# A change to a kernel

A Trainium2 kernel in raw Bass. Each change is traced through the code before it is run; then its result is given, and at the end why.

## The inputs

From the reference program:

~~~python
D_MODEL = 1024
BATCH = 1
SEQ = 512
DEPTH = 1
D_MIX = D_MODEL
N_GROUPS = 4
GROUP = D_MIX // N_GROUPS
HEAD_DIM = 64
LRU_BLOCKS = GROUP // HEAD_DIM
LRU_BLOCK_DIM = GROUP // LRU_BLOCKS
LRU_CONV = 4
LRU_C = 8.0
SC_CONV = 3
FOX_HEADS = GROUP // HEAD_DIM
NSA_HEADS = GROUP // HEAD_DIM
CMP_LEN = 32
CMP_STRIDE = 16
CMP_HIDDEN = 128
SLC_BLOCK = 64
SLC_TOPK = 16
WINDOW = 512
Q_BLOCK = 128
REL_BUCKETS = 32
REL_MAX_DIST = 128
D_FF = ((8 * D_MODEL // 3 + 255) // 256) * 256
NEG_INF = -1e30
BIG = 1e30
RMS_EPS = 1e-6
C_LRU_X = 0
C_LRU_G = C_LRU_X + GROUP
C_SC_B = C_LRU_G + GROUP
C_SC_C = C_SC_B + GROUP
C_SC_X = C_SC_C + GROUP
C_FOX_Q = C_SC_X + GROUP
C_FOX_K = C_FOX_Q + GROUP
C_FOX_V = C_FOX_K + GROUP
C_FOX_F = C_FOX_V + GROUP
C_NSA_Q = C_FOX_F + FOX_HEADS
C_NSA_KV = C_NSA_Q + GROUP
C_NSA_G = C_NSA_KV + 6 * HEAD_DIM
N_IN = C_NSA_G + 3 * NSA_HEADS
DEPTH_2 = 2
GRID_W = 64
CTX_LEN = 256
N_AB_LAYERS = (DEPTH_2 + 1) // 2
N_C_LAYERS = DEPTH_2 // 2
def setup_inputs(seed=0):
    out = dict(first_inputs(seed))
    for name, value in second_inputs(seed + 1).items():
        if name != "x":
            out[name + "_2"] = value
    return out
def setup_inputs(seed=0):
    import zlib
    import numpy as np
    out = dict(_drawn_inputs(seed))
    spreads = {}
    factors = {'lru_b_gates': 5.811,
     'fox_qk_norm': 3.736,
     'nsa_qk_norm': 3.867,
     'nsa_gate_bias': 8.0,
     'norm_ffn': 3.215,
     'norm1_g_2': 3.195,
     'rw_w2_2': 5.145,
     'rw_ln_w_2': 24.126,
     'rw_ln_b_2': 55.111,
     'mla_g_qa_2': 8.0,
     'mla_w_q_up_2': 2.976,
     'mla_g_kva_2': 6.112,
     'mla_g_q_2': 8.0,
     'mla_g_k_2': 8.0,
     'gqa_g_q_2': 8.0,
     'gqa_g_k_2': 8.0,
     'norm2_g_2': 3.938,
     'rw_k_k_2': 4.29,
     'router_b_2': 4.476}
    for name, (base, spread) in spreads.items():
        noise = np.random.default_rng([zlib.crc32(name.encode()), seed]).standard_normal(out[name].shape)
        drawn = base * np.exp(spread * noise) if base else spread * noise
        out[name] = jnp.asarray(drawn.astype(out[name].dtype))
    for name, factor in factors.items():
        out[name] = (out[name] * factor).astype(out[name].dtype)
    return out
~~~

## The kernel

This version passes the check below. Parts that the changes do not touch are left out, as marked.

~~~python
from contextlib import ExitStack, nullcontext
import numpy as np
import concourse.bass as bass
from concourse import mybir
P = 128
F32 = mybir.dt.float32
F32R = mybir.dt.float32r
U32 = mybir.dt.uint32
I32 = mybir.dt.int32
ALU = mybir.AluOpType
ACT = mybir.ActivationFunctionType
AX_X = mybir.AxisListType.X
D = 1024
KT = D // P
SEQ = 512
CTX = 256
ALLTOK = CTX + SEQ
HD = 64
# ... lines 19 to 26 left out
N_CMP = (SEQ - CMP_LEN) // CMP_STRIDE + 1
# ... lines 28 to 36 left out
    def __init__(self, nc, ctx):
        self.nc, self.ctx, self.sems, self.total = nc, ctx, {}, {}
# ... lines 39 to 44 left out
        self.sem(name)
        base = self.total[name]
        self.total[name] += n
        return base
# ... lines 49 to 54 stand in the diff
        self.loads, self.zeros = [], []
        k.stages.append(self)
    def count(self, name, n):
        return self.tally.sem(name), self.tally.claim(name, n)
    def beside(self, loads=(), zeros=()):
        self.loads, self.zeros = list(loads), list(zeros)
        self.arrived = self.count("extra_arrived", 16 * len(self.loads))
    def start_beside(self, pool):
        for dst, src in self.loads:
            pool.dma_start(dst, src).then_inc(self.arrived[0], 16)
        for x in self.zeros:
            self.nc.gpsimd.memset(x, 0.0)
    def wait_loads(self, eng):
        eng.wait_ge(self.arrived[0], self.arrived[1] + 16 * len(self.loads))
# ... lines 69 to 73 left out
    def scalar(self, act):
        pass
# ... lines 76 to 79 left out
def enter(stage, eng, me):
    if stage.k and me not in stage.flows:
        for other in ("tensor", "scalar", "vector", "gpsimd"):
            if other != me:
                eng.wait_ge(stage.tally.sem(other + "_stage_done"), stage.k)
def leave(stage, eng, me):
    eng.drain().then_inc(stage.tally.sem(me + "_stage_done"), 1)
class Ring:
    def __init__(self):
        self.order, self.at = [], 0
    @property
    def n(self):
        return len(self.order)
# ... lines 93 to 106 left out
def segments(tokens):
    return [(0, CTX), (CTX, ALLTOK)] if tokens == ALLTOK else [(CTX, ALLTOK)]
class Norm(Stage):
    REST_BY_POOL = 5
    def __init__(self, k, src, dst, tiles, group, segs, gain, ones, shift=None, parts=None):
        super().__init__(k)
        self.src, self.dst, self.tiles, self.group = src, dst, tiles, group
        self.gain, self.ones, self.shift, self.parts = gain, ones, shift, parts
# ... lines 115 to 119 left out
        self.squares = [self.count(f"norm_squares_{x}", n) for x, n in
                        (("act", tiles - len(self.by_vector)), ("dve", len(self.by_vector)))]
        self.sums, self.roots = self.count("norm_sums", 1), self.count("norm_roots", 1)
        self.inverses, self.spread = self.count("norm_inverses", 1), self.count("norm_spread", 1)
        self.scaled = self.count("norm_scaled", tiles)
        self.ready = self.count("norm_shifted", tiles) if shift is not None else self.scaled
        if parts is not None:
            self.rounded = self.count("operand_rounded", tiles)
            self.rest_dve = self.count("operand_rest_dve", tiles - self.REST_BY_POOL)
# ... lines 129 to 131 left out
    def wait_parts(self, eng, t):
        if t < self.REST_BY_POOL:
            eng.wait_ge(self.rest_pool[0], self.rest_pool[1] + t + 1)
        else:
            eng.wait_ge(self.rest_dve[0], self.rest_dve[1] + t - self.REST_BY_POOL + 1)
# ... lines 137 to 143 left out
    def tensor(self, pe):
# ... lines 145 to 153 left out
        for j in range(len(self.blocks)):
            rows = slice(32 * j, 32 * j + 32)
# ... lines 156 to 158 left out
    def scalar(self, act):
        s_, toks = self.nc.scalar, slice(self.first, self.end)
# ... lines 161 to 167 left out
        s_.activation(self.root(0, n), self.kern.ps[0][0:n, 0:self.width], ACT.Sqrt,
                      bias=self.kern.eps[0:n, 0:1]).then_inc(self.roots[0], 1)
        for t in range(self.tiles):
# ... lines 171 to 177 left out
            if self.parts is not None:
                s_.activation(self.parts[0][:, t, :], self.dst[:, t, toks], ACT.Copy).then_inc(self.rounded[0], 1)
    def rest(self, eng, me, t):
        me.wait_ge(self.rounded[0], self.rounded[1] + t + 1)
        return eng.tensor_tensor(out=self.parts[1][:, t, :], in0=self.dst[:, t, self.first:self.end],
                                 in1=self.parts[0][:, t, :].bitcast(F32), op=ALU.subtract)
    def vector(self, dve):
        v, W, toks = self.nc.vector, self.W, slice(self.first, self.end)
        for t in self.by_vector:
            x = self.src[:, t, toks]
            v.tensor_tensor(out=self.dst[:, t, toks], in0=x, in1=x, op=ALU.mult).then_inc(self.squares[1][0], 1)
# ... lines 189 to 191 left out
        dve.wait_ge(self.roots[0], self.roots[1] + 1)
        v.reciprocal(self.root(0, n), self.root(0, n)).then_inc(self.inverses[0], 1)
        dve.wait_ge(self.spread[0], self.spread[1] + 1)
# ... lines 195 to 201 left out
        if self.parts is not None:
            for t in range(self.REST_BY_POOL, self.tiles):
                self.rest(v, dve, t).then_inc(self.rest_dve[0], 1)
    def gpsimd(self, pool):
        if self.parts is not None:
            for t in range(self.REST_BY_POOL):
                self.rest(self.nc.gpsimd, pool, t).then_inc(self.rest_pool[0], 1)
class Split(Stage):
    def __init__(self, k, src, hi, lo, tiles=KT, behind=None, divided=False):
        super().__init__(k)
        self.src, self.hi, self.lo, self.tiles = src, hi, lo, tiles
        self.behind, self.divided = behind, divided
        if behind is not None:
            self.flows = ("scalar", "vector")
        self.rounded = self.count("operand_rounded", tiles)
        self.rest_dve = self.count("operand_rest_dve", tiles)
    def wait_parts(self, eng, t):
        eng.wait_ge(self.rest_dve[0], self.rest_dve[1] + t + 1)
    def scalar(self, act):
        if self.behind is not None:
            self.behind.wait_values(act)
        if self.ahead is not None:
            self.ahead.first_rounded(act)
        for t in range(self.tiles):
            if self.divided:
                self.behind.wait_divided(act, t)
            self.nc.scalar.activation(self.hi[:, t, :], self.src[:, t, :], ACT.Copy).then_inc(self.rounded[0], 1)
    def vector(self, dve):
        if self.ahead is not None:
            self.ahead.first_rest(dve)
        for t in range(self.tiles):
            dve.wait_ge(self.rounded[0], self.rounded[1] + t + 1)
            self.nc.vector.tensor_tensor(out=self.lo[:, t, :], in0=self.src[:, t, :], in1=self.hi[:, t, :].bitcast(F32),
                                         op=ALU.subtract).then_inc(self.rest_dve[0], 1)
class Project(Stage):
    def __init__(self, k, src, segs, tiles, out, at, gate=None, heads=False, source=None):
        super().__init__(k)
        self.source = source
        if source is not None:
            source.ahead, self.flows = self, ("tensor", "scalar", "vector")
        self.src, self.segs, self.tiles, self.out, self.gate, self.heads = src, segs, tiles, out, gate, heads
        self.items = -(-tiles // 2)
        self.first = k.ring.take(self.items)
        self.w_hi = k.part_r(at, 2, KT, P)
        k.tally.claim("weights_used", self.items)
        self.groups = [(t, s) for t in range(tiles) for s in segs]
        self.rounded, self.split = self.count("tile_rounded", tiles), self.count("tile_split", tiles)
        self.summed = self.count("tile_summed", len(self.groups))
        self.moved = [self.count(f"tile_moved_{e}", (len(self.groups) + 1 - e) // 2) for e in (0, 1)]
    def bank(self, n):
        a, b = self.groups[n][1]
        return self.kern.ps[n % 8][:, 0:b - a]
# ... lines 254 to 273 stand in the diff
            if t == 0 and self.source is not None:
                continue
            if n % len(self.segs) == 0:
                pe.wait_ge(self.split[0], self.split[1] + t + 1)
            if n >= 8:
# ... lines 279 to 287 stand in the diff
                pe.drain().then_inc(self.tally.sem("weights_used"), 1)
    def pieces(self, n):
        t, (a, b) = self.groups[n]
# ... lines 291 to 293 left out
    def round_tile(self, act, t):
# ... lines 295 to 298 left out
        self.nc.scalar.activation(self.w_hi[:, t % 2], self.tile_weights(self.kern.slots, t),
                                  ACT.Copy).then_inc(self.rounded[0], 1)
    def rest_tile(self, dve, t):
        dve.wait_ge(self.rounded[0], self.rounded[1] + t + 1)
        self.nc.vector.tensor_tensor(out=self.tile_weights(self.kern.slots_r, t), in0=self.tile_weights(self.kern.slots, t),
                                     in1=self.w_hi[:, t % 2].bitcast(F32), op=ALU.subtract).then_inc(self.split[0], 1)
    def first_rounded(self, act):
        self.round_tile(act, 0)
        self.round_tile(act, 1)
    def first_rest(self, dve):
        self.rest_tile(dve, 0)
        self.rest_tile(dve, 1)
# ... lines 311 to 339 left out
class TokenProject(Stage):
    def __init__(self, k, src, token_tiles, cols, out, source, split):
        super().__init__(k)
        self.src, self.token_tiles, self.cols, self.out = src, token_tiles, cols, out
        self.source, self.split_src, self.parts = source, split[0], split[1:]
# ... lines 345 to 350 left out
        self.rounded, self.rest_dve = self.count("operand_rounded", KT), self.count("operand_rest_dve", KT)
    def bank(self, n):
        return self.kern.ps[n % 4][:, 0:self.cols[self.groups[n][0]]]
    def wait_parts(self, eng, t):
        eng.wait_ge(self.rest_dve[0], self.rest_dve[1] + t + 1)
# ... lines 356 to 376 left out
    def scalar(self, act):
        for t in range(KT):
            self.source.wait_tile(act, t)
            self.nc.scalar.activation(self.parts[0][:, t, :], self.split_src[:, t, :], ACT.Copy).then_inc(self.rounded[0], 1)
        self.ahead.first_rounded(act)
# ... lines 382 to 391 left out
    def __init__(self, k, src, dst, segs, chunks, gate, source, first=None):
        super().__init__(k)
        self.source, self.flows = source, ("tensor", "scalar", "vector")
        self.src, self.dst, self.segs, self.chunks, self.gate = src, dst, segs, chunks, gate
        self.first = k.ring.take(3 * chunks) if first is None else first
        k.tally.claim("weights_used", 3 * chunks)
        self.rounded, self.split = self.count("weights_rounded", 3 * chunks), self.count("weights_split", 3 * chunks)
# ... lines 399 to 420 left out
        nc, kern, ns = self.nc, self.kern, self.ns
# ... lines 422 to 469 left out
        nc, kern, ns = self.nc, self.kern, self.ns
# ... lines 471 to 499 left out
        nc, kern, ns = self.nc, self.kern, self.ns
# ... lines 501 to 576 left out
    def __init__(self, k, units, d, work, eps=None):
        super().__init__(k)
        self.d = d
        self.eps = k.eps if eps is None else eps
        widths = sorted({x.shape[-1] for x, _ in units})
        self.groups = [[u for u in units if u[0].shape[-1] == w] for w in widths]
        self.units = [(g, j, x, gain) for g, us in enumerate(self.groups) for j, (x, gain) in enumerate(us)]
        self.widths, n = widths, len(units)
        self.sq = [self.count(f"head_squares_{e}", len(range(e, n, 2))) for e in (0, 1)]
        self.sum = self.count("head_sums", n)
        self.root = self.count("head_roots", len(widths))
        self.inv = self.count("head_inverses", len(widths))
        self.hot = self.count("head_onehot", 1)
        self.hi, self.lo = self.count("head_high", len(widths)), self.count("head_low", len(widths))
        self.spread = self.count("head_spread", n)
        self.done = self.count("head_normed", n)
        self.squares = k.part(work, 4, 512)
        self.parts = k.part_r(work + 2048, len(widths), 2, 512)
# ... lines 595 to 604 left out
    def bank(self, n):
        return self.kern.ps[2 + n % 6]
    def scalar(self, act):
        nc, kern = self.nc, self.kern
# ... lines 609 to 622 left out
        kern, d = self.kern, self.d
        for n, (g, j, x, _) in enumerate(self.units):
# ... lines 625 to 630 left out
        for n, (g, j, x, _) in enumerate(self.units):
# ... lines 632 to 644 left out
        v, kern, d = self.nc.vector, self.kern, self.d
        for n, (g, j, x, _) in enumerate(self.units):
# ... lines 647 to 662 left out
    def __init__(self, k, units, ones, d, eps=None):
        super().__init__(k)
        self.units, self.ones, self.d = units, ones, d
        self.eps = k.eps if eps is None else eps
        n = len(units)
        self.sq = self.count("norm_squares_act", n)
# ... lines 669 to 672 left out
        nc, kern, d = self.nc, self.kern, self.d
# ... lines 674 to 688 left out
        kern, d = self.kern, self.d
        for n, (x, _) in enumerate(self.units):
# ... lines 691 to 697 left out
        kern, d = self.kern, self.d
# ... lines 699 to 706 left out
    def __init__(self, k, units, rot_t, cos, sin, d):
        super().__init__(k)
        self.units, self.rot_t, self.cos, self.sin, self.d = units, rot_t, cos, sin, d
        self.rot = self.count("rope_rotated", len(units))
        self.scaled = self.count("rope_scaled", len(units))
        self.done = self.count("rope_done", len(units))
# ... lines 713 to 739 left out
    def __init__(self, k, d, keys, kv_heads, per_kv, q_tiles, q, key, value, out, bias=None, factor=None, add=False, ada=None, ada_at=0):
        super().__init__(k)
        self.ada, self.ada_at = ada, ada_at
        self.d, self.keys, self.hk, self.g, self.nt = d, keys, kv_heads, per_kv, q_tiles
        self.q, self.key, self.value, self.out, self.bias, self.factor, self.add = q, key, value, out, bias, factor, add
# ... lines 745 to 758 left out
        nc, kern = self.nc, self.kern
# ... lines 760 to 805 left out
        nc, kern = self.nc, self.kern
# ... lines 807 to 835 left out
        nc, kern = self.nc, self.kern
# ... lines 837 to 884 left out
        self.units, self.copies, self.needs, self.out, self.groups = units, copies, needs, out, groups
# ... lines 886 to 891 left out
        self.inv_moved, self.spread = self.count("blocks_moved", 1), self.count("head_spread", len(groups))
        keys = max(u[1] for u in units)
# ... lines 894 to 896 left out
        self.sums = k.part(at + 4 * keys, n)
        self.rows = k.part(at + 4 * keys + n, P)
# ... lines 899 to 905 left out
        groups, keys, _ = self.units[u]
        banks = self.kern.psum[:, 2 * (u % 2):2 * (u % 2) + 2, :]
# ... lines 908 to 915 left out
        t_, kern, U = self.nc.tensor, self.kern, len(self.units)
# ... lines 917 to 956 left out
        for g, (pairs, _) in enumerate(self.groups):
# ... lines 958 to 964 left out
        for dst, src in self.copies:
            self.nc.gpsimd.tensor_copy(dst, src).then_inc(self.staged[0], 1)
    def scalar(self, act):
        s_, U = self.nc.scalar, len(self.units)
# ... lines 969 to 989 left out
        v, kern, U = self.nc.vector, self.kern, len(self.units)
# ... lines 991 to 1009 left out
        for g, (pairs, dst) in enumerate(self.groups):
# ... lines 1011 to 1014 left out
    def __init__(self, k, groups):
        super().__init__(k)
        self.groups = groups
        self.turned = self.count("blocks_turned", len(groups))
        self.moved = self.count("blocks_moved", len(groups))
    def tensor(self, pe):
        for n, (blocks, _) in enumerate(self.groups):
# ... lines 1022 to 1026 left out
    def scalar(self, act):
        for n, (blocks, dst) in enumerate(self.groups):
            act.wait_ge(self.turned[0], self.turned[1] + n + 1)
            self.nc.scalar.activation(dst, self.kern.ps[n % 4][:, 0:P * len(blocks)],
                                      ACT.Copy).then_inc(self.moved[0], 1)
class FromHbm(Stage):
    def __init__(self, k, pairs):
        super().__init__(k)
        self.beside(pairs)
class ConvMixers(Stage):
    def __init__(self, k, z, y, work):
        super().__init__(k)
        self.z, self.y = z, y
        self.xc, self.r, self.i, self.b, self.t, self.g = (work[:, n * 1024:(n + 1) * 1024].rearrange(
            "p (c t) -> p c t", c=2) for n in range(6))
        self.v = self.count("mixer_vector", 5)
        self.a = self.count("mixer_scalar", 5)
        self.p = self.count("mixer_gates", 1)
# ... lines 1045 to 1125 left out
    def __init__(self, k, toks, rows):
        super().__init__(k)
        self.toks, self.rows = toks, rows
        self.turned = self.count("fox_turned", 1)
# ... lines 1130 to 1134 left out
    def scalar(self, act):
        act.wait_ge(self.turned[0], self.turned[1] + 1)
        self.nc.scalar.activation(self.rows, self.kern.ps[0][0:4, :], ACT.Copy)
class Scale(Stage):
    def __init__(self, k, items):
        super().__init__(k)
        self.items = items
# ... lines 1142 to 1145 left out
    def __init__(self, k, f, q_rows, k_rows, work):
        super().__init__(k)
        self.f, self.q_rows, self.k_rows = f, q_rows, k_rows
        self.x, self.e, self.c = (work[0:4, n * SEQ:(n + 1) * SEQ] for n in range(3))
        self.one = work[0:4, 3 * SEQ:4 * SEQ]
        self.v = self.count("fox_vector", 2)
        self.a = self.count("fox_scalar", 1)
        self.stored = self.count("fox_rows_stored", 64)
# ... lines 1154 to 1170 left out
    def scalar(self, act):
        s = self.nc.scalar
        act.wait_ge(self.v[0], self.v[1] + 1)
        s.activation(self.e, self.x, ACT.Exp, scale=-1.0)
        act.drain()
        s.activation(self.e, self.e, ACT.Ln, bias=self.kern.one[0:4, 0:1])
        act.drain().then_inc(self.a[0], 1)
# ... lines 1178 to 1218 left out
    def scalar(self, act):
        for j in (0, 1):
            act.wait_ge(self.p[0], self.p[1] + j + 1)
            self.nc.scalar.activation(self.hid[j][:, 0:N_CMP], self.kern.ps[j][:, 0:N_CMP],
                                      ACT.Gelu_apprx_tanh).then_inc(self.a[0], 1)
class NsaGates(Stage):
    def __init__(self, k, gates):
        super().__init__(k)
        self.gates = gates
        self.v = self.count("nsa_biased", 1)
        self.a = self.count("nsa_gates", 1)
# ... lines 1230 to 1237 left out
    def scalar(self, act):
        act.wait_ge(self.v[0], self.v[1] + 1)
        self.nc.scalar.activation(self.gates, self.gates, ACT.Sigmoid).then_inc(self.a[0], 1)
# ... lines 1241 to 1252 left out
    def count(self, name, n):
        return self.tally.sem(name), self.tally.claim(name, n)
    def rows(self, i):
        return self.kern.ada_rows[:, i % 2, :]
    def bank(self, i):
        return self.kern.psum[:, 1, :] if i % 2 == 0 else self.kern.psum[:, 3, :]
# ... lines 1259 to 1291 left out
    def __init__(self, k, x, tmp, padded):
        super().__init__(k)
        self.x, self.tmp, self.padded = x, tmp, padded
        self.a = self.count("silu_sigmoid", 1)
    def scalar(self, act):
        self.nc.scalar.activation(self.tmp, self.x, ACT.Sigmoid).then_inc(self.a[0], 1)
# ... lines 1298 to 1303 left out
    def __init__(self, k, items):
        super().__init__(k)
        self.items = items
# ... lines 1307 to 1312 left out
    def __init__(self, k, groups):
        super().__init__(k)
        self.groups = groups
        self.summed = self.count("local_summed", len(groups))
        self.moved = [self.count(f"local_moved_{e}", (len(groups) + 1 - e) // 2) for e in (0, 1)]
    def bank(self, n):
        dst = self.groups[n][1]
        return self.kern.ps[n % 8][0:dst.shape[0], 0:dst.shape[-1]]
# ... lines 1321 to 1337 left out
    def scalar(self, act):
        self.move(act, 0)
# ... lines 1340 to 1342 left out
    def __init__(self, k, p, tiles, mu, tmp, tanh, sigm):
        super().__init__(k)
        self.p, self.tiles, self.mu, self.tmp, self.tanh, self.sigm = p, tiles, mu, tmp, tanh, sigm
        self.v = self.count("shift_mixed", 1)
# ... lines 1347 to 1359 left out
    def scalar(self, act):
        act.wait_ge(self.v[0], self.v[1] + 1)
        self.nc.scalar.activation(self.tanh, self.tanh, ACT.Tanh)
        self.nc.scalar.activation(self.sigm, self.sigm, ACT.Sigmoid)
# ... lines 1364 to 1380 left out
    def bank(self, i):
        a, b = self.SEGS[self.items[i][3]]
        return self.kern.ps[i % 4][:, 0:b - a]
# ... lines 1384 to 1458 left out
class Wkv(Stage):
# ... lines 1460 to 1736 left out
    def gpsimd(self, pool):
# ... lines 1738 to 1761 left out
        for n in range(self.STEPS):
            for lv in range(self.LEVELS):
                m = w.joins[:, lv * CHUNK:(lv + 1) * CHUNK].rearrange("p (a t) -> p a t", a=1).broadcast_to([P, 4, CHUNK])
                for g in (0, 1):
# ... lines 1766 to 1770 left out
                    g_.tensor_tensor(out=w.lo[lv % 2][:, cols].rearrange("p (a t) -> p a t", a=4),
                                     in0=w.lt[:, cols].rearrange("p (a t) -> p a t", a=4), in1=m,
                                     op=ALU.mult).then_inc(self.sem("level_blocks"), 1)
                if lv == 1 and n + 1 < self.STEPS:
                    keyed(n + 1)
# ... lines 1776 to 1855 stand in the diff
    def __init__(self, k, n):
        self.n, self.over = n, 2 * n - 1
        self.tiles = N_EXP + self.over
# ... lines 1859 to 1877 left out
class MoeFront(Stage):
# ... lines 1879 to 1927 left out
    def round_item(self, act, j):
        self.kern.slot_ready(act, self.first + j)
        self.nc.scalar.activation(self.w_hi[:, j, :], self.kern.slot(self.first + j), ACT.Copy).then_inc(self.rounded[0], 1)
# ... lines 1931 to 1935 left out
    def first_rounded(self, act):
        self.round_item(act, 0)
        self.round_item(act, 1)
    def first_rest(self, dve):
        self.rest_item(dve, 0)
        self.rest_item(dve, 1)
# ... lines 1942 to 2055 left out
        def gates(v, ft):
            c = self.segs[v][1] - self.segs[v][0]
            act.wait_ge(self.gu[0], self.gu[1] + 2 * v + ft + 1)
            if v:
                act.wait_ge(self.hid[0], self.hid[1] + 2 * v + ft - 1)
            s_.activation(self.sigm[:, ft, 0:c], self.gu_bank(0, ft)[:, 0:c], ACT.Sigmoid).then_inc(self.gate_sig[0], 1)
# ... lines 2062 to 2211 left out
class SparseExperts(Stage):
    def __init__(self, k, m, base):
        super().__init__(k)
        self.m, self.T = m, m.tiles
        T = self.T
# ... lines 2217 to 2362 left out
    def gpsimd(self, pool):
        A, T = self.kern.A, self.T
# ... lines 2365 to 2397 left out
    def bank(self, u, kt):
        return self.kern.ps[4 * (u % 2) + kt // 2][:, kt % 2 * 256:(kt % 2 + 1) * 256]
# ... lines 2400 to 2405 left out
    def scalar(self, act):
        for i in range(self.n):
            s, base = self.landed[i]
            act.wait_ge(s, base + 32)
            self.nc.scalar.activation(self.rows[:, 0, i, :], self.rows[:, 0, i, :], ACT.Copy,
                                      scale=self.m.pair_weight[:, i:i + 1]).then_inc(self.weighed[0], 1)
# ... lines 2412 to 2442 left out
class Kernel:
    def __init__(self, nc, ctx, A):
# ... lines 2445 to 2449 left out
        def sb(name, shape):
            return ctx.enter_context(nc.sbuf_tensor(name, shape, F32))
# ... lines 2452 to 2476 left out
    def const(self, name, at, n=1):
        off = CONST_AT[name]
        return self.consts[:, off + at:off + at + n]
# ... lines 2480 to 2484 left out
    def part_r(self, at, *dims):
        return self.part(at, *dims, arena=self.arena_r)
    def part(self, at, *dims, parts=P, arena=None):
        n = int(np.prod(dims))
        assert at + n <= ARENA, (at, dims)
        v = (self.arena if arena is None else arena)[0:parts, at:at + n]
        if len(dims) == 1:
            return v
        names = "abc"[:len(dims)]
        return v.rearrange(f"p ({' '.join(names)}) -> p {' '.join(names)}", **{x: d for x, d in zip(names[1:], dims[1:])})
# ... lines 2495 to 2499 left out
    def block_one(self):
# ... lines 2501 to 2551 left out
        gate = lambda br: (lambda hh, t: gates[:, t, bass.ds(br * 4 + hh, 1)])
        q = lambda hh, t: heads[0:96, 8 + hh, bass.ds(t * P, P)]
        o = lambda hh, t: o_tok[:, t, bass.ds(hh * HD + 256, HD)]
        Attention(self, 96, N_CMP, 4, 1, 4, q, lambda hk, a, b: kc[:, a:b], lambda kt, n, hk: vc[0:N_CMP, :], o,
                  bias=lambda hh, t: cmp_bias[:, t, hh, 0:N_CMP], factor=gate(0))
        for br, key, v in ((1, 14, 256), (2, 15, 320)):
            Attention(self, 96, SEQ, 4, 1, 4, q, lambda hk, a, b, key=key: heads[0:96, key, a:b],
                      lambda kt, n, hk, v=v: toks[:, kt, v:v + HD], o,
                      bias=lambda hh, t: toe[:, hh, bass.ds(384 - t * P, SEQ)], factor=gate(br), add=True, ada=ada,
# ... lines 2561 to 2566 left out
        Project(self, mixed_lat, here, KT, lambda t, a, b: x[:, t, lat], KT * ALLTOK, gate=lambda t, a: self.one,
                source=out_norm)
# ... lines 2569 to 2580 left out
    def by_stream(self, x):
        return lambda t, a: x[:, t, (1 if a == 0 else 0):(1 if a == 0 else 0) + 1]
    def block_two(self):
        A, c, x, h = self.A, self.const, self.x_t, self.h_t
        every, lat = segments(ALLTOK), segments(SEQ)
# ... lines 2586 to 2596 left out
        h_parts = (self.part_r(4608, KT, ALLTOK), self.part_r(4608 + 6144, KT, ALLTOK))
        split = Norm(self, x, h, KT, KT, every, self.by_stream(gains[0]), c("ones_1024", 0, P), shift=self.by_stream(m[0][0]),
# ... lines 2599 to 2616 left out
        mla_t = self.part(0, 4, ALLTOK)
        pairs = [(f, t) for ts in ((0, 1), (2, 3, 4, 5)) for f in range(4) for t in ts]
        units = [([(q[0:96, 2 * f + e, t * P:(t + 1) * P], kk[0:96, 2 * f + e, 0:ALLTOK])], CTX if t < 2 else ALLTOK,
                  lambda kt, i=2 * f + e: v[:, kt, i * HD:(i + 1) * HD]) for f, t in pairs for e in (0, 1)]
        latent = PairAttention(self, units, [], lambda u: 0, lambda p: mla_t[:, pairs[p][0], pairs[p][1] * P:(pairs[p][1] + 1) * P],
                      [(range(2 * f, 2 * f + 2), mla_t[:, f, 0:CTX]) for f in range(4)]
                      + [(range(8 + 4 * f, 12 + 4 * f), mla_t[:, f, CTX:ALLTOK]) for f in range(4)], 3072, 19968)
        rw = self.part(3072, 15, ALLTOK)
        work = 3072 + 15 * ALLTOK
        h_parts = (self.part_r(work, KT, ALLTOK), self.h_r)
        split = Split(self, h, *h_parts, behind=latent)
# ... lines 2628 to 2639 left out
        w.w1, w.a1 = rw[:, 12, :], rw[:, 13, :]
        y, ksum = h[:, 0:4, :], h[:, 4:8, :]
        rwc = take(RWC_COLS)
        mixed.beside([(rwc, A["rw_consts"]), (A["x_keep"], x[:, :, :])])
        rwc_at = [0]
        def const(cols):
            rwc_at[0] += cols
            return rwc[:, rwc_at[0] - cols:rwc_at[0]]
# ... lines 2648 to 2654 stand in the diff
        w.kk, w.sq = x[:, 0:4, :], x[:, 4:8, :]
        slot_flat = self.slots[:, :, :].rearrange("p a c -> p (a c)")
        w.sums, w.rate = (slot_flat[:, i * 6144:(i + 1) * 6144].rearrange("p (q t) -> p q t", q=8) for i in (0, 1))
        w.e = take(2, 8, CHUNK + 1)
        w.en, w.bt, w.kt, w.vc, w.kd, w.s = (take(512) for _ in range(6))
        rows_at = at[0]
        w.br, w.kr, w.vr = (take(512) for _ in range(3))
# ... lines 2662 to 2664 left out
        w.wv, w.uv = w.w2, w.a2
        w.at, w.rt = (self.rstd[:, 0, :], self.rstd[:, 1, :]), (self.rstd[:, 2, :], self.rstd[:, 3, :])
        sq_flat = x[:, 4:8, :].rearrange("p a b -> p (a b)")
# ... lines 2668 to 2684 stand in the diff
        k1 = self.part(8192, 4, ALLTOK)
        v1 = self.part(11264, 6, 256)
        cos, sin = self.part(21504, 512, parts=HD), self.part(22016, 512, parts=HD)
        h_parts = (self.part_r(12800, KT, ALLTOK), self.h_r)
        split = TokenProject(self, h, list(range(6)), [256], lambda t, i: v1[:, t, :], mix, (h, *h_parts))
        Project(self, h_parts, lat, 8, lambda i, a, b: q1[0:HD, i, :], 12800 + KT * ALLTOK, heads=True, source=split)
        Project(self, h_parts, every, 2, lambda i, a, b: k1[0:HD, i, a:b], 12800 + KT * ALLTOK, heads=True)
        self.stages[-1].beside([(self.part(21504, 1024, parts=HD), A["gqa_rope"])])
# ... lines 2693 to 2697 left out
        half = ALLTOK // 2
# ... lines 2699 to 2710 left out
        h_parts = (self.part_r(0, KT, ALLTOK), self.h_r)
        split = Split(self, h[:, :, CTX:], h_parts[0][:, :, CTX:], h_parts[1][:, :, CTX:], behind=grouped, divided=True)
        Project(self, h_parts, lat, KT, lambda t, a, b: x[:, t, a:b], KT * ALLTOK, gate=self.by_stream(m[1][2]), source=split)
        self.moe(lat, gains[3], m[1][3], m[1][5], 1)
    def moe(self, segs, gain, shift, gate, layer):
# ... lines 2716 to 2724 left out
        source = self.stages[-1]
# ... lines 2726 to 2735 left out
def build(nc, A, out):
    with ExitStack() as ctx:
# ... lines 2738 to 2749 left out
        def _(sp):
# ... lines 2751 to 2774 left out
        def _(pe):
# ... lines 2776 to 2780 left out
        def _(act):
# ... lines 2782 to 2801 left out
def fmaj(v, tiles=None):
    v = np.asarray(v)
    v = v.reshape(v.shape[0], -1)
    return v.reshape(-1, P, v.shape[1]).transpose(1, 0, 2).reshape(P, -1)
# ... lines 2806 to 2913 left out
def rope_tables(lead, half, repeat_cos=True):
    inv = (np.float32(ROPE_THETA) ** (-np.arange(half, dtype=np.float32) / half)).astype(np.float32)
# ... lines 2916 to 2928 left out
ROPE_THETA, GRID_W = 10000.0, 64
RWC_COLS = 1056 + 10 * 64 + 128 + 512 + 256 + 14
def host_block_two(i):
# ... lines 2932 to 2969 left out
    twice = lambda m: np.tile(np.asarray(m, np.float32), (2, 1))
    def joins(m):
        return (s // (2 * m) == t // (2 * m)) & (s % (2 * m) < m) & (t % (2 * m) >= m)
    csts = np.zeros((P, 4, 8), np.float32)
    vecs = [n("rw_w0")[0, 0], n("rw_w0")[0, 1], n("rw_a0")[0, 0], n("rw_a0")[0, 1], n("rw_k_k")[0], n("rw_k_a")[0]]
    for j, x in enumerate(vecs):
        csts[:, :, j] = fmaj(x)
# ... lines 2977 to 2989 stand in the diff
        "ctx": n("ctx")[0].T.reshape(KT, P, CTX).transpose(1, 0, 2), "c": fmaj(c2),
        "mla_q_up": n("mla_w_q_up")[0].reshape(3, P, 768).transpose(1, 0, 2), "mla_rope": mla_rope, "gqa_rope": gqa_rope,
        "mla_kv_up": np.concatenate([wk.reshape(P, -1), wv.reshape(P, -1)], axis=1),
        "rw_mu": fmaj(n("rw_mu")[0]), "rw_consts": rw_consts, "rw_g2": n("rw_g2")[0], "moe_consts": moe_consts(),
    }
    return items, consts, extra
def kernel(**inputs):
# ... lines 2997 to 3002 left out
    A, feed = {}, {}
    for name, a in arrays.items():
        a = np.ascontiguousarray(a, dtype=np.float32)
        feed[f"in_{name}"] = a
        A[name] = nc.dram_tensor(f"in_{name}", a.shape, F32, kind="ExternalInput").ap()
    A["x_keep"] = nc.dram_tensor("x_keep", [P, KT, ALLTOK], F32, kind="Internal").ap()
    A["h_rows"] = nc.dram_tensor("h_rows", [ALLTOK, D], F32, kind="Internal").ap()
    A["y_rows"] = nc.dram_tensor("y_rows", [27 * P, D], F32, kind="Internal").ap()
# ... lines 3011 to 3014 left out
~~~

## The check

Each version is built for the chip and then run in the instruction-level simulator with its race detector on. The run must end, and the outputs must be finite and agree with the reference within bounds. A version can fail by a data race, a semaphore race, a deadlock, NaN or inf, wrong values, a read of memory that it has not written, or a refusal by the build. The simulator fills memory that was never written with NaN and refuses most reads of bytes that still belong to an earlier tile.

## Change 1, to the kernel above

~~~diff
--- before.py
+++ after.py
@@ -49,6 +49,7 @@
 class Stage:
     flows = ()
     ahead = None
+    order = tuple(range(KT))
     def __init__(self, k):
         self.k, self.nc, self.tally = len(k.stages), k.nc, k.tally
         self.kern = k
@@ -254,20 +255,22 @@
     def tile_weights(self, slots, t):
         w = slots[:, (self.first + t // 2) % SLOTS, :].rearrange("p (k c) -> p k c", k=KT)
         return w[:, :, t % 2 * P:(t % 2 + 1) * P]
+    def operand(self, part, kt, a, b):
+        x = self.src[part]
+        return x[kt][:, a:b] if isinstance(x, list) else x[:, kt, a:b]
     def first_tile(self, pe):
-        hi, lo = self.src
         w_hi, w_lo = self.w_hi[:, 0], self.tile_weights(self.kern.slots_r, 0)
         pe.wait_ge(self.split[0], self.split[1] + 1)
-        for kt in range(KT):
+        order = self.source.order
+        for kt in order:
             self.source.wait_parts(pe, kt)
             for n, (a, b) in enumerate(self.segs):
-                for i, (w, x) in enumerate(((w_hi, hi), (w_hi, lo), (w_lo, hi))):
-                    last = self.nc.tensor.matmul(self.bank(n), w[:, kt, :], x[:, kt, a:b], start=(kt == i == 0),
-                                                 stop=(kt == KT - 1 and i == 2))
-                if kt == KT - 1:
+                for i, (w, part) in enumerate(((w_hi, 0), (w_hi, 1), (w_lo, 0))):
+                    last = self.nc.tensor.matmul(self.bank(n), w[:, kt, :], self.operand(part, kt, a, b),
+                                                 start=(kt == order[0] and i == 0), stop=(kt == order[-1] and i == 2))
+                if kt == order[-1]:
                     last.then_inc(self.summed[0], 1)
     def tensor(self, pe):
-        hi, lo = self.src
         if self.source is not None:
             self.first_tile(pe)
         for n, (t, (a, b)) in enumerate(self.groups):
@@ -279,9 +282,9 @@
                 s, base = self.moved[n % 2]
                 pe.wait_ge(s, base + (n - 8) // 2 + 1)
             w_hi, w_lo = self.w_hi[:, t % 2], self.tile_weights(self.kern.slots_r, t)
-            passes = [(w, x, kt) for kt in range(KT) for w, x in ((w_hi, hi), (w_hi, lo), (w_lo, hi))]
-            for i, (w, x, kt) in enumerate(passes):
-                last = self.nc.tensor.matmul(self.bank(n), w[:, kt, :], x[:, kt, a:b], start=(i == 0),
+            passes = [(w, part, kt) for kt in range(KT) for w, part in ((w_hi, 0), (w_hi, 1), (w_lo, 0))]
+            for i, (w, part, kt) in enumerate(passes):
+                last = self.nc.tensor.matmul(self.bank(n), w[:, kt, :], self.operand(part, kt, a, b), start=(i == 0),
                                              stop=(i == len(passes) - 1))
             last.then_inc(self.summed[0], 1)
             if n % len(self.segs) == len(self.segs) - 1 and (t % 2 or t == self.tiles - 1):
@@ -1776,80 +1779,117 @@
             if n + 1 < self.STEPS:
                 more_factors(n + 1)
 class RwkvOut(Stage):
-    def __init__(self, k, y, ksum, r, v, g, mean_ones, sum_ones, vecs, eps, tmp):
+    order = (4, 5, 6, 7, 0, 1, 2, 3)
+    def __init__(self, k, y, ks, r, v, g, latent, centre, ones, rows, spread, vecs, eps, squares, inverse, parts):
         super().__init__(k)
-        self.y, self.ks, self.r, self.v_, self.g = y, ksum, r, v, g
-        self.mean_ones, self.sum_ones, self.vecs, self.eps, self.tmp = mean_ones, sum_ones, vecs, eps, tmp
-        self.units = [(c, s) for c in range(4) for s in segments(ALLTOK)]
-        n = len(self.units)
-        self.keys = self.count("keys_weighed", n)
-        self.sums = self.count("norm_sums", n)
-        self.squares = self.count("norm_squares_dve", n)
-        self.variances = self.count("variance_sums", n)
-        self.roots = self.count("norm_roots", n)
-    def parts(self, n):
-        c, (a, b) = self.units[n]
-        return c, b - a, [x[:, c, a:b] for x in (self.y, self.ks, self.r, self.v_, self.g)] + [self.tmp[:, n % 2, 0:b - a]]
-    def bank(self, n, i):
-        return self.kern.ps[n % 2 * 3 + i][:, 0:self.parts(n)[1]]
+        self.y, self.ks, self.r, self.v, self.g, self.latent = y, ks, r, v, g, latent
+        self.centre, self.ones, self.rows, self.spread_rows = centre, ones, rows, spread
+        self.vecs, self.eps, self.sq, self.inv, self.parts = vecs, eps, squares, inverse, parts
+        names = (("keys_weighed", 4), ("norm_sums", 4), ("norm_squares_act", 4), ("norm_scaled", 4), ("head_sums", 4),
+                 ("norm_shifted", 4), ("variance_sums", 1), ("norm_roots", 1), ("norm_inverses", 1), ("head_spread", 4),
+                 ("head_normed", 4), ("operand_rounded", 8), ("operand_rest_dve", 8))
+        (self.keys, self.centred, self.squares, self.gated, self.bonus, self.weighed, self.variances, self.roots,
+         self.inverses, self.spread, self.normed, self.rounded, self.rest_dve) = (self.count(x, c) for x, c in names)
+    def wait_parts(self, eng, t):
+        eng.wait_ge(self.rest_dve[0], self.rest_dve[1] + self.order.index(t) + 1)
+    def banks(self, i):
+        return self.kern.psum[:, i:i + 2, :].rearrange("p a b -> p (a b)")[:, 256:256 + ALLTOK]
     def tensor(self, pe):
-        t = self.nc.tensor
-        def variance(n):
-            pe.wait_ge(self.squares[0], self.squares[1] + n + 1)
-            t.matmul(self.bank(n, 2), self.mean_ones, self.parts(n)[2][5], start=True,
-                     stop=True).then_inc(self.variances[0], 1)
-        for n in range(len(self.units)):
-            _, _, (y, ks, r, v, g, tmp) = self.parts(n)
-            pe.wait_ge(self.keys[0], self.keys[1] + n + 1)
-            t.matmul(self.bank(n, 0), self.mean_ones, y, start=True, stop=True)
-            t.matmul(self.bank(n, 1), self.sum_ones, ks, start=True, stop=True).then_inc(self.sums[0], 1)
-            if n:
-                variance(n - 1)
-        variance(len(self.units) - 1)
+        t, psum = self.nc.tensor, self.kern.ps
+        segs = ((0, CTX), (CTX, ALLTOK))
+        def variance(c):
+            pe.wait_ge(self.squares[0], self.squares[1] + c + 1)
+            for j in range(3):
+                last = t.matmul(psum[6][32 * j:32 * j + 32, 0:256], self.rows[:, c * 32:(c + 1) * 32],
+                                self.sq[:, c % 2, j * 256:(j + 1) * 256], start=(c == 0), stop=(c == 3))
+            if c == 3:
+                last.then_inc(self.variances[0], 1)
+        for c in range(4):
+            if c >= 2:
+                pe.wait_ge(self.squares[0], self.squares[1] + c - 1)
+                pe.wait_ge(self.gated[0], self.gated[1] + c - 1)
+            for a, b in segs:
+                last = t.matmul(self.banks(2 * (c % 2))[:, a:b], self.centre, self.y[:, c, a:b], start=True, stop=True)
+            last.then_inc(self.centred[0], 1)
+            if c:
+                variance(c - 1)
+                pe.wait_ge(self.weighed[0], self.weighed[1] + c)
+            pe.wait_ge(self.keys[0], self.keys[1] + c + 1)
+            for a, b in segs:
+                last = t.matmul(self.banks(4)[:, a:b], self.ones, self.ks[:, c, a:b], start=True, stop=True)
+            last.then_inc(self.bonus[0], 1)
+        variance(3)
+        pe.wait_ge(self.inverses[0], self.inverses[1] + 1)
+        for c in range(4):
+            if c == 3:
+                pe.wait_ge(self.normed[0], self.normed[1] + 1)
+            for j in range(3):
+                at = slice(32 * j, 32 * j + 32)
+                last = t.matmul(self.banks((2, 4, 6, 2)[c])[:, j * 256:(j + 1) * 256], self.spread_rows[at, c * P:(c + 1) * P],
+                                self.inv[at, :], start=True, stop=True)
+            last.then_inc(self.spread[0], 1)
     def scalar(self, act):
-        for n in range(len(self.units)):
-            act.wait_ge(self.variances[0], self.variances[1] + n + 1)
-            self.nc.scalar.activation(self.parts(n)[2][5], self.bank(n, 2), ACT.Sqrt,
-                                      bias=self.eps).then_inc(self.roots[0], 1)
+        s_ = self.nc.scalar
+        def high(kt):
+            x = self.y[:, kt, :] if kt < 4 else self.latent[:, kt - 4, :]
+            s_.activation(self.parts[0][:, kt, :], x, ACT.Copy).then_inc(self.rounded[0], 1)
+        def square(c):
+            act.wait_ge(self.centred[0], self.centred[1] + c + 1)
+            s_.activation(self.sq[:, c % 2, :], self.banks(2 * (c % 2)), ACT.Square).then_inc(self.squares[0], 1)
+        high(4)
+        high(5)
+        square(0)
+        high(6)
+        square(1)
+        high(7)
+        square(2)
+        self.ahead.first_rounded(act)
+        square(3)
+        act.wait_ge(self.variances[0], self.variances[1] + 1)
+        s_.activation(self.inv, self.kern.ps[6][0:96, 0:256], ACT.Sqrt, bias=self.eps[0:96, :],
+                      scale=1.0 / HD).then_inc(self.roots[0], 1)
+        for c in range(4):
+            act.wait_ge(self.normed[0], self.normed[1] + c + 1)
+            high(c)
     def vector(self, dve):
-        e = self.nc.vector
-        def keys(n):
-            c, _, (y, ks, r, v, g, tmp) = self.parts(n)
-            e.scalar_tensor_tensor(out=ks, in0=ks, scalar=self.vecs[:, 8 + c:9 + c], in1=r, op0=ALU.mult, op1=ALU.mult)
-            dve.drain().then_inc(self.keys[0], 1)
-        def centre(n):
-            c, _, (y, ks, r, v, g, tmp) = self.parts(n)
-            dve.wait_ge(self.sums[0], self.sums[1] + n + 1)
-            e.tensor_tensor(out=y, in0=y, in1=self.bank(n, 0), op=ALU.subtract)
-            e.tensor_tensor(out=ks, in0=v, in1=self.bank(n, 1), op=ALU.mult)
+        v = self.nc.vector
+        def rest(kt):
+            x = self.y[:, kt, :] if kt < 4 else self.latent[:, kt - 4, :]
+            dve.wait_ge(self.rounded[0], self.rounded[1] + self.order.index(kt) + 1)
+            v.tensor_tensor(out=self.parts[1][kt], in0=x, in1=self.parts[0][:, kt, :].bitcast(F32),
+                            op=ALU.subtract).then_inc(self.rest_dve[0], 1)
+        def keys(c):
+            v.scalar_tensor_tensor(out=self.ks[:, c, :], in0=self.ks[:, c, :], scalar=self.vecs[:, 8 + c:9 + c],
+                                   in1=self.r[:, c, :], op0=ALU.mult, op1=ALU.mult).then_inc(self.keys[0], 1)
+        def gates(c):
+            y, ks, g = self.y[:, c, :], self.ks[:, c, :], self.g[:, c, :]
+            dve.wait_ge(self.centred[0], self.centred[1] + c + 1)
+            v.tensor_tensor(out=y, in0=g, in1=self.banks(2 * (c % 2)), op=ALU.mult).then_inc(self.gated[0], 1)
+            dve.wait_ge(self.bonus[0], self.bonus[1] + c + 1)
+            v.tensor_tensor(out=ks, in0=self.v[:, c, :], in1=self.banks(4), op=ALU.mult).then_inc(self.weighed[0], 1)
             dve.drain()
-            e.tensor_tensor(out=tmp, in0=y, in1=y, op=ALU.mult)
-            dve.drain().then_inc(self.squares[0], 1)
-        def finish(n):
-            c, _, (y, ks, r, v, g, tmp) = self.parts(n)
-            dve.wait_ge(self.roots[0], self.roots[1] + n + 1)
-            e.reciprocal(tmp, tmp)
+            v.scalar_tensor_tensor(out=ks, in0=ks, scalar=self.vecs[:, 4 + c:5 + c], in1=g, op0=ALU.add, op1=ALU.mult)
+        keys(0)
+        for c in range(4):
+            if c < 3:
+                keys(c + 1)
+            gates(c)
+        for kt in range(4, 8):
+            rest(kt)
+        dve.wait_ge(self.roots[0], self.roots[1] + 1)
+        v.reciprocal(self.inv, self.inv).then_inc(self.inverses[0], 1)
+        self.ahead.first_rest(dve)
+        for c in range(4):
+            y = self.y[:, c, :]
+            dve.wait_ge(self.spread[0], self.spread[1] + c + 1)
+            v.scalar_tensor_tensor(out=y, in0=y, scalar=self.vecs[:, c:c + 1], in1=self.banks((2, 4, 6, 2)[c]), op0=ALU.mult,
+                                   op1=ALU.mult)
             dve.drain()
-            e.scalar_tensor_tensor(out=y, in0=y, scalar=self.vecs[:, c:c + 1], in1=tmp, op0=ALU.mult, op1=ALU.mult)
-            dve.drain()
-            e.scalar_tensor_tensor(out=y, in0=y, scalar=self.vecs[:, 4 + c:5 + c], in1=ks, op0=ALU.add, op1=ALU.add)
-            dve.drain()
-            e.tensor_tensor(out=y, in0=y, in1=g, op=ALU.mult)
-        keys(0)
-        for n in range(len(self.units)):
-            centre(n)
-            if n + 1 < len(self.units):
-                keys(n + 1)
-            if n:
-                finish(n - 1)
-        finish(len(self.units) - 1)
-class Copy(Stage):
-    def __init__(self, k, pairs):
-        super().__init__(k)
-        self.pairs = pairs
-    def scalar(self, act):
-        for dst, src in self.pairs:
-            self.nc.scalar.activation(dst, src, ACT.Copy)
+            v.tensor_tensor(out=y, in0=y, in1=self.ks[:, c, :], op=ALU.add).then_inc(self.normed[0], 1)
+            if c:
+                rest(c - 1)
+        rest(3)
+        self.wait_loads(dve)
 class MoeViews:
     CONSTS = (("upper", P), ("ones", P), ("lanes", P), ("before4", 16), ("before16", 256), ("thresholds", 5), ("jump0", 16),
               ("first_slot", 16), ("tile_slot", 27), ("overflow_no", 11), ("token_6", 12), ("token_4", 8))
@@ -2648,7 +2688,7 @@
         w.w2, w.a2, w.csts = const(512), const(512), const(32)
         w.strict, w.incl, w.first_low, w.first_up, w.eye = (const(CHUNK) for _ in range(5))
         w.joins, w.head_rows, w.head_spread = const(5 * CHUNK), const(P), const(4 * P)
-        w.head_ones, head_mean = const(P), const(P)
+        w.head_ones, head_centre = const(P), const(P)
         out_vecs = rwc[:, rwc_at[0]:rwc_at[0] + 12]
         const(12)
         w.tiny, gn_eps = const(1), const(1)
@@ -2668,17 +2708,18 @@
         w.lt, w.x, w.xt, w.t1, lo0, lo1 = (sq_flat[:, 512 * i:512 * (i + 1)] for i in range(6))
         w.lo = (lo0, lo1)
         WkvPrep(self, w, y, ksum)
+        g2 = self.part(23400, 512)
+        self.stages[-1].beside([(g2, A["rw_g2"])])
         Wkv(self, w, y, ksum)
         g = self.part(ARENA - 3072, 4, ALLTOK)
-        g2 = self.part(work + 16 + RWC_COLS, 512)
-        FromHbm(self, [(g2, A["rw_g2"]), (x[:, :, :], A["x_keep"])])
         LocalProject(self, [([(g2[:, f * P:(f + 1) * P], rw[:, 14, a:b])], g[:, f, a:b]) for f in range(4) for a, b in every])
-        y4, ks4 = h[:, 0:4, :], h[:, 4:8, :]
-        RwkvOut(self, y4, ks4, rw[:, 0:4, :], rw[:, 8:12, :], g, head_mean, w.head_ones, out_vecs, gn_eps, self.rstd)
-        Copy(self, [(h[:, 4 + f, :], mla_t[:, f, :]) for f in range(4)])
-        h_parts = (self.part_r(0, KT, ALLTOK), self.h_r)
-        split = Split(self, h, *h_parts)
-        Project(self, h_parts, every, KT, lambda t, a, b: x[:, t, a:b], KT * ALLTOK, gate=self.by_stream(m[0][2]), source=split)
+        h_parts = (self.part_r(3072, KT, ALLTOK),
+                   [self.h_r[:, f, :] for f in range(4)] + [self.part_r(17300 + f * ALLTOK, ALLTOK) for f in range(4)])
+        out = RwkvOut(self, h[:, 0:4, :], h[:, 4:8, :], rw[:, 0:4, :], rw[:, 8:12, :], g, mla_t, head_centre, w.head_ones,
+                      w.head_rows, w.head_spread, out_vecs, gn_eps, self.rstd[:, 0:3, :].rearrange("p a b -> p (a b)").rearrange(
+                          "p (c t) -> p c t", c=2), self.rstd[0:96, 3, 0:256], h_parts)
+        out.beside([(x[:, :, :], A["x_keep"])])
+        Project(self, h_parts, every, KT, lambda t, a, b: x[:, t, a:b], 12288, gate=self.by_stream(m[0][2]), source=out)
         self.moe(every, gains[1], m[0][3], m[0][5], 0)
         mix = Norm(self, x, h, KT, KT, every, self.by_stream(gains[2]), c("ones_1024", 0, P), shift=self.by_stream(m[1][0]))
         q1 = self.part(0, 16, SEQ)
@@ -2977,13 +3018,12 @@
     p, q = np.arange(P)[:, None], np.arange(P)[None, :]
     same = (p // 64 == q // 64).astype(np.float32)
     head_rows = np.concatenate([np.arange(32)[None, :] == 2 * c + p // 64 for c in range(4)], axis=1).astype(np.float32)
-    head_spread = np.zeros((P, 4 * P), np.float32)
-    head_spread[0:32] = np.concatenate([np.arange(32)[:, None] == 2 * c + q // 64 for c in range(4)], axis=1)
+    head_spread = np.concatenate([p % 32 == 2 * c + q // 64 for c in range(4)], axis=1).astype(np.float32)
     rw_consts = np.concatenate(
         [n("rw_w2")[0].reshape(P, RW_DIM), n("rw_a2")[0].reshape(P, RW_DIM), csts.reshape(P, 32),
          twice(s < t), twice(s <= t), twice(joins(1).T), twice(joins(1)), twice(s == t)]
         + [twice(joins(2 ** l)) for l in range(1, 6)]
-        + [head_rows, head_spread, same, same / 64, fmaj(n("rw_ln_w")[0]), fmaj(n("rw_ln_b")[0]),
+        + [head_rows, head_spread, same, np.eye(P) - same / 64, fmaj(n("rw_ln_w")[0]), fmaj(n("rw_ln_b")[0]),
            fmaj(n("rw_r_k")[0].reshape(-1)), np.full((P, 1), 1e-12), np.full((P, 1), 64e-5)], axis=1).astype(np.float32)
     c2 = np.stack([n("c")[0], n("c_ctx")], axis=1)
     extra = {
~~~

### Trace

1. The hunks in order.
 - `Stage.order = tuple(range(KT))`: a new default.
 - `Project.operand`: `src[part]` may be a list. `first_tile` walks `source.order`.
 - `Project.tensor`: passes hold a part index.
 - `RwkvOut` rewritten: banks 0-7, thirteen counts, `rstd`, parts. `Copy` removed.
 - `head_mean` becomes `head_centre`.
 - g2 goes to arena 23400, loaded beside WkvPrep. FromHbm, Copy and Split go. hi is at 3072, lo is four `h_r` rows plus 17300 onward, `w_hi` is at 12288, and x is reloaded beside RwkvOut.
 - Host: `head_spread` fills 128 rows, and the mean matrix becomes `np.eye(P) - same / 64`.

2. Project. Does the start flag survive reordering? With order (4..7,0..3), `start=(kt == order[0] and i == 0)` fires once per segment at kt=4, and stop fires at kt=3, i=2. The printed sources (Norm, Split, TokenProject) are Stages and get order 0..7, so the old flags result. `x[kt][:, a:b]` on the list has the same shape as `x[:, kt, a:b]`. Closed.

3. Counts. Thirteen names meet thirteen targets. ACT rounds 4,5,6,7,0,1,2,3. DVE runs rest 4..7, then rest(0) at c=1, rest(1) at c=2, rest(2) at c=3, then rest(3). `order.index(t) + 1` gives 1..4 for 4..7 and 5..8 for 0..3, so the PE's wait for kt=4 is 1 and for kt=3 is 8. Closed.

4. Arithmetic. `eye - same/64` is symmetric, so the product is y minus its head mean. The old form is ((yc·inv)·w + b + v·sum)·g. The new one is (g·yc)·w·inv + (v·sum + b)·g, with vecs 0-3, 4-7 and 8-11 as before. The sum of squares goes through `scale=1.0 / HD, bias=64e-5`. The same value.

5. PSUM shapes. `banks(i)` is flat columns 256..1023. Segment (0,256) is the second half of bank i, and (256,768) is all of bank i+1. Spread pieces of 256 fall in i, i+1 and i+1, none crossing a bank. Variance writes bank 6, partitions 0-31, 32-63 and 64-95, start at c=0 and stop at c=3. The PSUM page makes zero regions per bank × quadrant, so the three groups do not clear each other. Rows 8-31 of each block sum to zero, and the root is of eps, so it is finite.

6. Bank reuse by hand. c=0 fills 0,1, and c=1 fills 2,3. c=2 refills 0,1 after `squares` ≥ 1 and `gated` ≥ 1. c=3 refills 2,3 after 2 and 2. Banks 4,5 are refilled after `weighed` ≥ c. Spread c=0,1,2 use 2,3 / 4,5 / 6,7 after `inverses`, which DVE reaches only after all gates, the drain and ACT's root. Spread c=3 reuses 2,3 after `normed` ≥ 1. `first_tile` writes 0,1, whose readers finished before `inverses`. Closed for write hazards.

7. `sq` has two slots. square(2) overwrites slot 0, which variance(0) read. It waits for centred 3, whose matmul follows variance(0) on the PE. The TensorE page says matmuls complete in program order. square(3) waits for centred 4, after variance(1). Width: `rstd[:, 0:3, :]` is 1536 = 2·768, and row 3 holds the inverses. Closed.

8. DVE neighbours. In gates, ks is written, then `dve.drain()`, then read. y of c is written before that drain and read only after the reciprocal. The last ks write has no drain of its own, but `dve.drain()` stands inside the final c=0 step before any ks is added. keys(c) writes ks, and gates(c) overwrites it only after the PE's bonus product. Closed.

9. Cycle? ACT: high(4),(5), square(0), ..., `first_rounded`, square(3), root. DVE reaches `rest` after the gates, which need centred and bonus 4. The PE needs squares up to 2 for centred 4, up to 3 for bonus 4, and ACT supplies three squares before and around `first_rounded`. That call waits for weight slots, whose printed claims depend on earlier stages only. The slot loader is left out. high(0) needs normed 1, while rest(0) comes after normed 2. No cycle in the printed lines.

10. Arena. rw is 3072..14592, r is 3072..6144, v is 9216..12288. hi(4..7) lands on 6144..9216, rows of rw that RwkvOut never reads. hi(0..3) lands on r, after `normed`, so after every keys(c). `w_hi` is 12288..14336, over rw rows 12-14, last read by LocalProject, and RwkvOut has no flows, so ACT waits at entry. The rwc block is 2606 wide. The old g2 at `work + 16 + RWC_COLS` puts its end at 17214, under 17300. lo(4..7) is 17300..20372. mla_t stays at 0..3072. lo(0..3) is written in place over y, as Split did over its source. ks in h[4:8] is not overwritten.

11. Is g2 at 23400..23912 clear of Wkv and of g at `ARENA - 3072`? The visible takes after 17214 are 1040 for CHUNK 64 plus nine of 512, reaching 22862. Lines 2662-2664 are left out, and so is ARENA. An overlap with the part of g[3] that group 7 writes would be harmless: group n is written only after its own matmul, and g[3] is written by groups 6 and 7. With ARENA at 24000, for instance, g starts at 20928, and group 6 writes 23232..23488, which touches only g2 columns already used. A larger ARENA, such as 24576, would let group 5 or 6 overwrite weights still to be read. The deciding number is unseen, so this remains open.

12. Loads. g2 used to be waited for through FromHbm with no explicit wait in the next stage, so a stage's loads are covered by the stage machinery. g2 is loaded two stages before its reader. The reload of x begins after Wkv and LocalProject. Project's vector flow skips the entry wait, and `self.wait_loads(dve)` stands last in RwkvOut's vector code. Project's move lines are left out. A gated sum into x needs two tensors, which a plain ACTIVATE does not take.

13. Do two engines read one bank? square(c) on ACT and `in1=self.banks(2 * (c % 2))` on DVE both wait only for centred. The PSUM page says that two engines reading one bank × quadrant collide on the chip, and nothing orders these two reads. This is a hazard on silicon. In memory terms it is read against read, with no write unordered. Whether the check's detector counts it is not shown.

14. Spread j=1 and j=2 are row tiles 32 and 64 writing one bank. The PSUM page warns of this pair too. Both are on the PE queue in disjoint columns. Again a chip hazard, with no unordered data access between engines.

15. Operands. Each DVE instruction has at most one PSUM input, the K=32 products start at partitions 0/32/64 on both sides, and the outputs are fp32. `head_spread` now has real rows at 32-95, which spread j=1,2 need. Legal.

16. Weighing. Values, counts, reuse and order all close. The risks are the unordered ACT/DVE reads of one bank, the row tiles sharing a bank, and the unseen ARENA against g2. The riskiest new access is hi(0..3) written over r, closed by `act.wait_ge(self.normed[0], self.normed[1] + c + 1)`. The forecast is a pass, with a race as the main alternative.

Verdict before the run: it passes the check (chance of passing: 66 in 100).

### Result

The version failed with a data race.

~~~text
PsumBankConflict: PSUM bank conflict (core 0): Activation READ(psum) and the earlier DVE READ(psum) both use PSUM bank 0, partitions 0-31, and nothing orders them: the earlier instruction is DVE instruction #1947 and engine Activation is only synchronized with DVE instructions through #1944.
Prior Instruction I-24945 : DVE TensorTensor wait:S[norm_sums]>=8 out=[dt.float32@h_t_set:[[6144, 128], [1, 768]]] in=[dt.float32@arena_set+20928:[[24000, 128], [1, 768]], dt.float32@psum_set+256:[[4096, 128], [1, 768]]] op=AluOpType.mult  update:S[norm_scaled]++1
Current Instruction I-19940 : ACT Activation wait:S[norm_sums]>=8 out=[dt.float32@rstd_set:[[2048, 128], [1, 768]]] in=[dt.float32@psum_set+256:[[4096, 128], [1, 768]], 0, 1, 0] func=ActivationFunctionType.Square  update:S[norm_squares_act]++1
~~~

## Trying a fix

Step 13 found this. `square(0)` (I-19940) and the `gates(0)` product (I-24945) both wait for `norm_sums` >= 8, then read bank 0 unordered. ACT must also wait for `gated`, which closes no cycle. Step 14's row tiles share a bank likewise, so a drain parts them.

~~~diff
--- before.py
+++ after.py
@@ -1826,4 +1826,6 @@
             for j in range(3):
                 at = slice(32 * j, 32 * j + 32)
+                if j == 2:
+                    pe.drain()
                 last = t.matmul(self.banks((2, 4, 6, 2)[c])[:, j * 256:(j + 1) * 256], self.spread_rows[at, c * P:(c + 1) * P],
                                 self.inv[at, :], start=True, stop=True)
@@ -1836,4 +1838,5 @@
         def square(c):
             act.wait_ge(self.centred[0], self.centred[1] + c + 1)
+            act.wait_ge(self.gated[0], self.gated[1] + c + 1)
             s_.activation(self.sq[:, c % 2, :], self.banks(2 * (c % 2)), ACT.Square).then_inc(self.squares[0], 1)
         high(4)
~~~

Each square now follows the DVE read of its banks, and the next refill still waits for both readers. `gates(c)` increments `gated` before it waits for `bonus`, whose product needs only squares up to c-1, so no cycle arises. No count changes. The message gives an arena of 24000, so g2 meets g only in columns already used. The left-out move lines around the reload of x remain the main risk; a pass is more likely than not. Chance of passing: 77 in 100.

The patched version passed the check.

The run confirms that the patched version builds, ends and passes with both hunks in; it was not run on a chip. The added wait in `square(c)` cures the reported conflict. It also puts each square behind the DVE work queued before that product. The drain orders spread j=1 before j=2, but no run tested it alone, so the pass does not prove that hunk. The forecast's doubt about the reload of x rests on left-out move lines.

## Why change 1 failed

The deciding rule is on the PSUM page of the Trainium skill: two different engines on one bank × 32-partition quadrant must be ordered, reads against reads included. Before the change these lines were safe because DVE alone read the mean and bonus banks, while ACT read only the variance bank, and the squares were made from `y` into `tmp` in SBUF.

A chip would be harmed too. The page measured ScalarE-read with VectorE-read on one bank × quadrant as `PSUM_COLLISION` on every execute when the streams overlapped, mostly with wrong data read.

The trace in hindsight. Step 13 named the exact pair, then set it aside: "In memory terms it is read against read, with no write unordered." It left the checker's view open, and step 16 forecast a pass. The assumption was that a race needs a write. The check's list does not name a bank conflict, but the PSUM page says that reads against reads collide, and the two printed waits on `centred` showed before the run that nothing orders these two.

Step 6 closed bank reuse only "for write hazards", the same narrowing.

Step 14's second fault is real by the PSUM page. In the failing version spread j=1 and j=2 are row tiles 32 and 64 into bank i+1. No message shows it. The patched version puts `pe.drain()` between the two.

Step 11's open number is now known. The message's row stride gives an arena of 24000, and the step's own sum for that size finds the overlap with g harmless. Lines 2662-2664 are still left out, but the patched version passed with g2 at 23400.

To carry over. When two different engines access one PSUM bank × 32-partition quadrant, check that one access is ordered after the other, whatever columns they touch and even when both only read: two reads count as a conflict in the checker and on the chip.
